# A change to a kernel

A Trainium2 kernel in raw Bass for eight cores. Each change is traced through the code before it is run; then its result is given, and at the end why.

## The inputs

From the reference program:

~~~python
D_MODEL = 1024
BATCH = 4
SEQ = 4096
DEPTH = 1
D_MIX = 2 * D_MODEL
D_POOL = D_MIX // 2
D_MLSTM = D_MIX - D_POOL
POOL_WINDOWS = (2, 4, 8, 16)
N_POOL_GROUPS = len(POOL_WINDOWS)
POOL_GROUP_DIM = D_POOL // N_POOL_GROUPS
N_HEADS = 4
HEAD_DIM = D_MLSTM // N_HEADS
QKV_BLOCK = 4
N_QKV_BLOCKS = D_MLSTM // QKV_BLOCK
CONV_WIDTH = 5
CHUNK = 128
N_DIRS = 2
EPS = 1e-6
NEG_INF = -1e30
def setup_inputs(seed: int = 0) -> dict:
    key = jax.random.key(seed)
    ks = jax.random.split(key, 20)
    nrm = jax.random.normal
    f32 = jnp.float32
    x = nrm(ks[0], (BATCH, SEQ, D_MODEL), f32)
    norm_in_g = 1.0 + 0.1 * nrm(ks[1], (DEPTH, D_MODEL), f32)
    w_in = nrm(ks[2], (DEPTH, D_MODEL, 2 * D_MIX), f32) * D_MODEL ** -0.5
    pool_w = nrm(ks[3], (DEPTH, N_POOL_GROUPS, POOL_GROUP_DIM, POOL_GROUP_DIM), f32) * POOL_GROUP_DIM ** -0.5
    pool_scale = 1.0 + 0.1 * nrm(ks[4], (DEPTH, D_POOL), f32)
    conv_w = nrm(ks[5], (DEPTH, CONV_WIDTH, D_MLSTM), f32) * CONV_WIDTH ** -0.5
    conv_b = 0.01 * nrm(ks[6], (DEPTH, D_MLSTM), f32)
    w_q = nrm(ks[7], (DEPTH, N_QKV_BLOCKS, QKV_BLOCK, QKV_BLOCK), f32) * QKV_BLOCK ** -0.5
    w_k = nrm(ks[8], (DEPTH, N_QKV_BLOCKS, QKV_BLOCK, QKV_BLOCK), f32) * QKV_BLOCK ** -0.5
    w_v = nrm(ks[9], (DEPTH, N_QKV_BLOCKS, QKV_BLOCK, QKV_BLOCK), f32) * QKV_BLOCK ** -0.5
    w_gates = nrm(ks[10], (DEPTH, N_DIRS, 3 * D_MLSTM, 2 * N_HEADS), f32) * (3 * D_MLSTM) ** -0.5
    b_i = 0.1 * nrm(ks[11], (DEPTH, N_DIRS, N_HEADS), f32)
    b_f = jnp.linspace(3.0, 6.0, N_HEADS, dtype=f32) + 0.1 * nrm(ks[12], (DEPTH, N_DIRS, N_HEADS), f32)
    b_gates = jnp.concatenate([b_i, b_f], axis=-1)
    mh_norm_w = 1.0 + 0.1 * nrm(ks[13], (DEPTH, D_MLSTM), f32)
    skip_w = 1.0 + 0.1 * nrm(ks[14], (DEPTH, D_MLSTM), f32)
    w_out = nrm(ks[15], (DEPTH, D_MIX, D_MODEL), f32) * D_MIX ** -0.5
    norm_out_g = 1.0 + 0.1 * nrm(ks[16], (D_MODEL,), f32)
    return {"x": x, "norm_in_g": norm_in_g, "w_in": w_in, "pool_w": pool_w, "pool_scale": pool_scale,
            "conv_w": conv_w, "conv_b": conv_b, "w_q": w_q, "w_k": w_k, "w_v": w_v,
            "w_gates": w_gates, "b_gates": b_gates, "mh_norm_w": mh_norm_w, "skip_w": skip_w,
            "w_out": w_out, "norm_out_g": norm_out_g}
~~~

## The kernel

This version passes the check below. Parts that the changes do not touch are left out, as marked.

~~~python
import numpy as np
import concourse.bass as bass
import concourse.mybir as mybir
from concourse.bass_utils import run_bass_kernel_spmd
F32 = mybir.dt.float32
BF16 = mybir.dt.bfloat16
AF = mybir.ActivationFunctionType
ALU = mybir.AluOpType
D = 1024
SEQ = 4096
NOWN = 2048
EPS = 1e-6
POOL_WINDOWS = (2, 4, 8, 16)
BAND_AT = [0, 130, 262, 398]
BAND_END_AT = [542, 671, 801, 933]
N_BAND = 1072
def merged(*lists):
    placed = []
    for n, elements in enumerate(lists):
        total = sum(w for w, _ in elements) or 1.0
        at = 0.0
        for j, (w, steps) in enumerate(elements):
            placed.append((at / total, n, j, steps))
            at += w
    placed.sort(key=lambda p: p[:3])
    return [s for p in placed for s in p[3]]
def x_list(tiles):
    out = []
    for x in tiles:
        ahead = [("xstat", x + 2)] if x + 2 < 32 else []
        more = [("xdma", x + 3)] if 5 <= x + 3 < 32 else []
        out.append((1.0, [("xn", x)] + ahead))
        out.append((1.0, [("xtr", x)] + more + ([("utst", x // 4)] if x % 4 == 3 and x >= 15 else [])))
    return out
# ... lines 35 to 53 left out
def kv_list(T):
    return [(0.5, [("ct", T), ("vt", T, 0)]), (0.5, [("vt", T, 1), ("va1", T)] + ([("vrst", T)] if T >= 16 else []))]
def scan_list(d, T, kv=()):
    upd = T != (31 if d == 0 else 16)
    out = [(0.6, [("S", 0, T), ("srst", T), ("ctst", T)])] + list(kv) if d == 0 else []
    def u(h):
        return [("U", d, T, h), ("X", d, T, h)] if upd else []
    def cb(h):
        return [("cb", d, T, h)] if upd else []
    def ev(h):
        return [("hf", T, h)] if d == 0 else [("ho", T, h)]
    out.append((0.8, [("B", d, T, 0)]))
    out.append((1.4, [("dn", d, T, 0)] + u(0)))
    out.append((1.4, ev(0) + ev(1) + cb(0) + u(1)))
    out.append((0.8, cb(1) + [("B", d, T, 1)]))
    out.append((1.4, [("dn", d, T, 1)] + u(2)))
    out.append((1.4, ev(2) + ev(3) + cb(2) + u(3)))
    out.append((0.1, cb(3) + ([("hfst", T)] if d == 0 and T < 30 else [])))
    return out
def b_list(b):
    out = [(2.0, [("gate", b), ("gb1", b)]), (3.5, [("gexp", b), ("gln", b)])]
    if b < 4:
        out += [(2.0, [("suf", b)]), (0.8, [("gc", b), ("gz", b)]), (1.0, [("gx", b)])]
        for T in range(4 * b, 4 * b + 4):
            out += kv_list(T)
        out.append((0.8, []))
        for h in range(4):
            out.append((1.0, [("UU", b, h), ("X1", b, h)] + ([("cb", 0, 15, h)] if b == 3 else [])))
        return out
    out += [(0.8, [("gc", b), ("gz", b)]), (1.0, [("gx", b)])]
    out += kv_list(4 * b)
    for T in range(4 * b, 4 * b + 4):
        out += scan_list(0, T, kv_list(T + 1) if T % 4 != 3 else ())
    return out
def px_elements(T):
    return [(1.75, [("px", T, 0)]), (1.75, [("px", T, 1)])]
def bulk_list(p):
    first, second = px_elements(2 * p + 1), px_elements(2 * p) if p >= 8 else []
    if p == 15:
        return first + second + [(1.75, [("mz", p, j)]) for j in range(4)]
    out = first + [(1.75, [("pz", p + 1, 0)]), (1.75, [("pz", p + 1, 1)])]
    out += [(0.35, [("band", p + 1, 0)]), (1.75, [("pz", p + 1, 2)]), (0.35, [("band", p + 1, 1)]), (1.75, [("pz", p + 1, 3)])]
    if p == 7:
        return out + [(0.35, [("band", 8, 2)]), (0.35, [("band", 8, 3)])]
    out += [(0.0, ([("wld", "out2")] if p == 14 else []) + [("ldu", p - 1)]), (0.35, [("band", p + 1, 2)]), second[0], (0.35, [("band", p + 1, 3)]), second[1]]
    return out + [(1.75, [("mz", p, j)]) for j in range(4)]
def fa_list(T):
    return [(2.5, [("bn", T)]), (2.0, [("rs", T)]), (0.5, [("nm", T)]), (2.5, [("hn", T)]), (0.5, [("sct", T)]),
            (1.5, [("hT", T), ("ymt", T)]), (5.0, [("ym", T)])]
def fb_list(T):
    return [(3.5, [("wo", T, 0), ("oo", T, 0)]), (4.5, [("wo", T, 1), ("oo", T, 1)]), (1.5, [("osq", T)]), (1.0, [("os", T)]),
            (1.0, [("outt", T), ("outst", T)])]
def fold_lists(b):
    if b == 0:
        return [(0.3, [("bdt", i)]) for i in range(32)] + [(0.3, [("fold", cc)]) for cc in range(8)] + [(0.3, [("foldev",)])]
    if b == 1:
        return [(1.5, [("aq", h), ("aqev", h)]) for h in range(2)] + [(0.5, [("ldpw",)])]
    if b == 2:
        return [(1.0, [("pws", g)]) for g in range(4)] + [(1.0, [("pfold", i)]) for i in range(4)]
    if b == 3:
        return [(1.0, [("pfold", i)]) for i in range(4, 16)]
    return []
WEIGHTS_AT = {1: [("wld", "pxT")], 2: [("wld", "pz")]}
def order():
    steps = [("xdma", x) for x in range(5)] + [("xstat", 0), ("xstat", 1)]
    steps += [s for _, e in x_list(range(0, 4)) for s in e]
    steps += [("wld", "mx")] + [("cd", j) for j in range(5)]
    steps += [s for _, e in x_list([4]) for s in e]
    for b in range(8):
        steps += WEIGHTS_AT.get(b, [])
        steps += merged(a_list(b), b_list(b - 1) if b > 0 else [], x_list([x for x in range(4 * b + 5, 4 * b + 9) if x < 32]),
                        fold_lists(b))
        if b == 7:
            steps += [("ldu", 14), ("wld", "out")]
    bulk = []
    for p in range(14, 6, -1):
        bulk += bulk_list(p)
    share = sum(w for w, _ in bulk) / 16
    steps += merged(b_list(7), bulk_list(15))
    steps += [("ldx", 30), ("ldx", 29)]
    for T in range(31, 15, -1):
        if T >= 17:
            steps += [("ldc", T - 1), ("ldqv", T - 1)]
        if T == 30:
            steps += [("ldx", 31)]
        if 16 <= T <= 28:
            steps += [("ldx", T)]
        if T == 30:
            steps += [("ldh", 29)]
        if 17 <= T <= 29:
            steps += [("ldh", T - 1)]
        part, w = [], 0.0
        while bulk and (w + bulk[0][0] / 2 <= share * 1.001 or T == 16):
            part.append(bulk.pop(0))
            w += part[-1][0]
        steps += merged(scan_list(1, T) + ([(6.0, [])] if T <= 17 else []), fa_list(T + 1) if T < 31 else [], fb_list(T + 2) if 16 < T < 30 else [], part)
    steps += merged(fa_list(16) + [(3.0, [])], fb_list(18) + fb_list(17)) + [s for _, e in fb_list(16) for s in e]
    return steps
def mm_drain(st):
    kind = st[0]
    return {"mx": ("act", "mx"),
            "conv": ("act", "conv"), "q": ("dve", "q"), "gate": ("dve", "gb1"), "gc": ("act", "gx"), "vt": ("dve", "vt"), "S": ("dve", "SR"), "px": ("act", "px"),
            "pz": ("act", "pz"), "mz": ("act", "mz"), "band": ("dve", "band"), "hT": ("dve", "ymt"), "wo": ("dve", "oo"),
            "aq": ("dve", "aqev"), "pfold": ("act", "pfold")}.get(kind)
class Plan:
    def __init__(self, steps):
        self.steps = steps
        self.nth, self.total = {}, {}
        self.use, self.freed = {}, {"mm": [], "pd": [], "bb": []}
        for st in steps:
            self.total[st[0]] = self.total.get(st[0], 0) + 1
            assert st not in self.nth, st
# ... lines 166 to 182 left out
    def take(self, ring, st, engine, drain):
        self.use[st] = len(self.freed[ring])
        self.freed[ring].append((engine, drain))
class Lane:
    def __init__(self, name, eng, sems, plan):
        self.name, self.eng, self.sems, self.plan = name, eng, sems, plan
        self.seen = {}
    def wait_ge(self, sem, n):
        if n > self.seen.get(sem, 0):
            self.eng.wait_ge(self.sems[sem], n)
            self.seen[sem] = n
    def after(self, engine, *step):
        self.wait_ge(engine + "_" + step[0], self.plan.nth[step])
class Sems(dict):
    def __init__(self, nc):
        super().__init__()
        self.nc = nc
    def __missing__(self, name):
        self[name] = self.nc.alloc_semaphore(name="s_" + name)
        return self[name]
class K:
    pass
def bank_free(pe, ring, depth, st):
    u = pe.plan.use[st]
    if u >= depth:
        engine, drain = pe.plan.freed[ring][u - depth]
        pe.after(engine, *drain)
def mm(lane, k, *st):
    return k.MM[lane.plan.use[st] % 4]
def build_program():
    nc = bass.Bass("TRN2", target_bir_lowering=False)
    k = K()
    def din(name, shape, dt=F32):
        return nc.dram_tensor(name, shape, dt, kind="ExternalInput").ap()
# ... lines 217 to 229 left out
    k.out = nc.dram_tensor("out", [NOWN, D], F32, kind="ExternalOutput").ap()
    def dscr(name, shape, dt):
        return nc.dram_tensor(name, shape, dt, kind="Internal").ap()
# ... lines 233 to 240 left out
    at = [16512]
    def area(size):
        o = at[0]
        at[0] += (size + 31) // 32 * 32
        return o
    def sb(name, shape, dt, offset):
        return nc.alloc_sbuf_tensor_at("sb_" + name, shape, dt, offset=offset)
    def fresh(name, shape, dt):
        n = 1
        for s in shape[1:]:
            n *= s
        return sb(name, shape, dt, area(n * (4 if dt == F32 else 2)))
# ... lines 253 to 255 left out
    k.WPX = fresh("w_px", [128, 8, D], BF16)
    k.WPZ = fresh("w_pz", [128, 8, D], BF16)
    k.CST = fresh("cst", [128, 3 * 128], F32)
    k.IDB = fresh("idb", [128, 128], BF16)
    k.G_OUT = fresh("g_out", [128, D], F32)
    k.BND = fresh("bnd", [128, N_BAND], BF16)
    k.SM = fresh("sm", [128, 80], F32)
    k.GA = fresh("ga", [128, 16, 8], F32)
    k.GF = fresh("gf", [128, 16, 8], F32)
    k.GD = fresh("gd", [128, 16, 8], F32)
    k.W1 = fresh("w1", [128, 4, 4], F32)
    k.DB = fresh("db", [128, 4], F32)
    k.ZG = fresh("zg", [128, 4, 16], F32)
    k.EX = fresh("ex", [128, 4, 8], F32)
    k.SPL = fresh("spl", [128, 4, 8], F32)
    k.SUF = fresh("suf", [128, 5, 4], F32)
    k.ZW = fresh("zw", [128, 4, 8], F32)
    k.MH = fresh("mh", [128, 4], F32)
    k.SSR = fresh("ssr", [128, 16], F32)
    k.SS = fresh("ss", [128, 8], F32)
    k.DN = fresh("dn", [128, 8], F32)
    k.BS = fresh("bs", [128, 4, 6], F32)
    k.MV = fresh("mv", [128, 4, 2], F32)
    k.RS = fresh("rs", [128, 12], F32)
    k.CS = [fresh(f"cs{h}", [128, 2, 257], F32) for h in range(4)]
    k.ST = [fresh(f"st{i}", [128, 4, 128], BF16) for i in range(2)]
    k.SR = fresh("sr", [128, 4, 128], BF16)
    k.JUNK = fresh("junk", [128, D], BF16)
    o_cb, o_hf = area(4 * 2 * 1056), area(12352)
    k.CB = [[sb(f"cb{i}_{h}", [128, 2, 257], BF16, o_cb + (i * 4 + h) * 1056) for h in range(4)] for i in range(2)]
# ... lines 286 to 305 left out
    k.HN = sb("hn", [128, D], BF16, o + 14336)
# ... lines 307 to 331 left out
    k.OO = [sb(f"oo{i}", [128, D], F32, o + i * 4096) for i in range(2)] + [sb("oo2", [128, D], F32, o_oo2)]
# ... lines 333 to 336 left out
    k.MM = [nc.alloc_psum_tensor(f"ps_mm{i}", [128, 512], F32) for i in range(4)]
    k.BB = nc.alloc_psum_tensor("ps_bb", [128, 2, 512], F32)
    k.PD = nc.alloc_psum_tensor("ps_pd", [128, 2, 512], F32)
    k.LF, k.LR, k.ONES = [k.CST[:, i * 128:(i + 1) * 128] for i in range(3)]
    k.CONVB, k.WN, k.SKIP, k.CW, k.GBIAS = k.SM[:, 0:8], k.SM[:, 8:16], k.SM[:, 16:24], k.SM[:, 24:64], k.SM[:, 64:80]
    sems = Sems(nc)
    plan = Plan(order())
    sp_program(Lane("sp", nc.sync, sems, plan), k)
    pool_program(Lane("pool", nc.gpsimd, sems, plan), k)
    act_program(Lane("act", nc.scalar, sems, plan), k)
    dve_program(Lane("dve", nc.vector, sems, plan), k)
    pe_program(Lane("pe", nc.tensor, sems, plan), k)
    for i in range(3):
        nc.sync.wait_ge(sems[f"outst{i}"], 16 * len([T for T in range(16, 32) if T % 3 == i]))
    return nc
def nth_of(T, ring):
    return len([t for t in range(16, T + 1) if t % ring == T % ring])
def sp_program(sp, k):
    s, e = sp.sems, sp.eng
    for kind, *a in sp.plan.steps:
        if kind == "xdma":
            x = a[0]
            if x >= 5:
# ... lines 360 to 397 left out
        elif kind == "ct":
            T = a[0]
# ... lines 400 to 406 left out
        elif kind == "ctst":
            T = a[0]
            sp.wait_ge(f"ct{T % 4}", 16 * (T // 4 + 1))
            e.dma_start(out=k.CT_s[T - 16, :, :], in_=k.CT[T % 4][:]).then_inc(s[f"ctst{T % 4}"], 16)
        elif kind == "srst":
            T = a[0]
            sp.after("dve", "SR", 0, T)
            e.dma_start(out=k.SR_s[T - 16, :, :].rearrange("p (h t) -> p h t", t=128), in_=k.SR[:, :, :]).then_inc(s["srst"], 16)
        elif kind == "vrst":
            T = a[0]
# ... lines 417 to 420 left out
        elif kind == "hfst":
            T = a[0]
            sp.after("act", "hf", T, 3)
            e.dma_start(out=k.HF_s[T - 16, :, :], in_=k.HF[T % 2][:]).then_inc(s[f"hfst{T % 2}"], 16)
        elif kind == "ldpw":
            sp.after("pe", "aq", 1)
            e.dma_start(out=k.PWF[:, :, :], in_=k.pool_w.rearrange("(k p) d -> p k d", p=128)).then_inc(s["c_pw"], 16)
            e.dma_start(out=k.SCL[:], in_=k.bcast[:, 2 * D:3 * D]).then_inc(s["c_pw"], 16)
            e.dma_start(out=k.G_OUT[:], in_=k.bcast[:, D:2 * D]).then_inc(s["c_gout"], 16)
        elif kind == "ldu":
            p = a[0]
# ... lines 432 to 446 left out
        elif kind == "ldc":
            T = a[0]
# ... lines 449 to 455 left out
            sp.wait_ge(f"cst{b % 2}", 16 * ((b - 4) // 2 + 1))
            e.dma_start(out=k.C3[T % 3][:, :, :], in_=k.C_s[b - 4, :, i * 1024:(i + 1) * 1024].rearrange("p (c q) -> p c q", q=128)).then_inc(s[f"ldc{T % 3}"], 16)
        elif kind == "ldqv":
            T = a[0]
# ... lines 460 to 464 left out
            sp.wait_ge(f"qst{b % 2}", 16 * ((b - 4) // 2 + 1))
            e.dma_start(out=k.Q3[T % 2][:, :, :], in_=k.Q_s[b - 4, :, i * 1024:(i + 1) * 1024].rearrange("p (c q) -> p c q", q=128)).then_inc(s[f"ldqv{T % 2}"], 16)
            sp.after("pe", "U", 0, 30, 3)
            if T <= 29:
                sp.after("pe", "U", 1, T + 2, 3)
            sp.wait_ge(f"vrst{T % 2}", 16 * nth_of(T, 2))
            e.dma_start(out=k.VA3[T % 2][:, :, :], in_=k.VAR_s[T - 16, :, :].rearrange("p (h e) -> p h e", e=257)).then_inc(s[f"ldqv{T % 2}"], 16)
            sp.after("pe", "vt", 31, 1)
            sp.after("dve", "xn", 31)
            sp.wait_ge(f"ctst{T % 4}", 16 * (T // 4 - 3))
            e.dma_start(out=k.CT3[T % 2][:], in_=k.CT_s[T - 16, :, :]).then_inc(s[f"ldqv{T % 2}"], 16)
            sp.wait_ge("srst", 16 * (T - 15))
            e.dma_start(out=k.ST[T % 2][:, :, :], in_=k.SR_s[T - 16, :, :].rearrange("p (h t) -> p h t", t=128)).then_inc(s[f"ldqv{T % 2}"], 16)
        elif kind == "ldh":
            T = a[0]
# ... lines 480 to 487 left out
            sp.wait_ge(f"hfst{T % 2}", 16 * nth_of(T, 2))
            e.dma_start(out=k.HF3[(31 - T) % 3][:], in_=k.HF_s[T - 16, :, :]).then_inc(s[f"ldh{(31 - T) % 3}"], 16)
        elif kind == "ldx":
            T = a[0]
# ... lines 492 to 495 left out
                sp.wait_ge("ctst0", 64)
                sp.wait_ge("ctst1", 64)
            elif T == 29:
                sp.after("pe", "vt", 31, 1)
                sp.after("pe", "gate", 7)
                sp.after("pe", "conv", 7, 7)
            else:
                sp.wait_ge(f"outst{T % 3}", 16 * ldx_nth(T + 3))
            e.dma_start(out=k.OO[T % 3][:], in_=k.xl[T * 128:(T + 1) * 128, :]).then_inc(s[f"ldx{T % 3}"], 16)
        elif kind == "outst":
            T = a[0]
            sp.after("dve", "outt", T)
            e.dma_start(out=k.out[(T - 16) * 128:(T - 15) * 128, :], in_=k.OO[T % 3][:]).then_inc(s[f"outst{T % 3}"], 16)
def ct_free(lane, T):
    if T < 20:
        lane.after("pe", "UU", T // 4 - 1 if T < 16 else 3, 3)
    else:
        lane.after("pe", "U", 0, T - 4, 3)
        lane.wait_ge(f"ctst{T % 4}", 16 * ((T - 4) // 4 - 3))
def c_of(lane, k, T):
    if T == 31:
        lane.after("act", "conv", 7, 7)
        return k.CTB[1][:, 3, :, :]
    lane.wait_ge(f"ldc{T % 3}", 16 * (ldx_nth(T) - (1 if T % 3 == 1 else 0)))
    return k.C3[T % 3]
def qv_of(lane, k, T):
    if T == 31:
        lane.after("dve", "q", 7, 7)
        lane.after("dve", "vt", 31, 1)
        lane.after("pool", "va1", 31)
        lane.after("dve", "SR", 0, 31)
        lane.wait_ge("ct3", 128)
        return k.QTB[1][:, 3, :, :], k.VAR[1], k.CT[3], k.SR
    lane.wait_ge(f"ldqv{T % 2}", 64 * ((31 - T) // 2 + (1 - T % 2)))
    return k.Q3[T % 2], k.VA3[T % 2], k.CT3[T % 2], k.ST[T % 2]
def ldx_nth(T):
    return len([t for t in range(T, 32) if t % 3 == T % 3])
def xt_of(x):
    return x if x in (3, 4) else x % 3
def xt_nth(x):
    return len([t for t in range(x + 1) if xt_of(t) == xt_of(x)])
def transposed(x):
    return f"tr{x % 2}", 16 * sum(2 if t >= 4 and t % 4 == 0 else 1 for t in range(x % 2, x + 1, 2))
def wait_u(lane, x):
    lane.wait_ge(*transposed(x))
    if x >= 1:
        lane.wait_ge(*transposed(x - 1))
def pool_program(pool, k):
    s, e = pool.sems, pool.eng
    w_in_v = k.w_in.rearrange("(kc p) c -> p kc c", p=128)
    e.dma_start(out=k.IDB[:], in_=k.ident[:, :], max_dma_last_dim=4096).then_inc(s["c_idb"], 16)
    load_w_mx(pool, k, w_in_v, 0)
    e.memset(k.MH[:], -0.5).then_inc(s["pool_mh"], 1)
    e.memset(k.SUF[:, 3, :], 0.0).then_inc(s["pool_suf3"], 1)
    pool.wait_ge("pool_mh", 1)
    for kind, *a in pool.plan.steps:
        if kind == "xstat":
            x = a[0]
            c = (x % 4) * 4
            pool.after("act", "xstat", x)
            if x >= 4:
                pool.after("dve", "xn", x - 4)
            e.tensor_scalar(out=k.SSR[:, c + 1:c + 2], in0=k.SSR[:, c:c + 1], scalar1=1.0 / D, scalar2=EPS,
                            op0=ALU.mult, op1=ALU.add).then_inc(s["pool_xms"], 1)
            pool.wait_ge("pool_xms", x + 1)
            e.tensor_tensor(out=k.SSR[:, c + 2:c + 3], in0=k.SSR[:, c + 1:c + 2], in1=k.MH[:, 0:1],
                            op=ALU.pow).then_inc(s["pool_xstat"], 1)
        elif kind == "cd":
            j = a[0]
            pool.wait_ge("c_idb", 16)
            pool.wait_ge("c_sm", 16)
            e.tensor_tensor(out=k.CD[:, j * 8:(j + 1) * 8, :], in0=k.IDB[:, :].unsqueeze(1).broadcast_to([128, 8, 128]),
                            in1=k.CW[:, j * 8:(j + 1) * 8].unsqueeze(2).broadcast_to([128, 8, 128]), op=ALU.mult).then_inc(s["pool_cd"], 1)
        elif kind == "edge":
            if a[0] == 0:
# ... lines 571 to 584 left out
        elif kind == "suf":
# ... lines 586 to 589 left out
            e.tensor_copy(out=k.SUF[:, 2, :], in_=k.SPL[:, 3, 0:4])
            e.tensor_tensor(out=k.SUF[:, 1, :], in0=k.SPL[:, 2, 0:4], in1=k.SPL[:, 3, 0:4], op=ALU.add).then_inc(s["pool_sufs"], 1)
            pool.wait_ge("pool_sufs", n + 1)
            e.tensor_tensor(out=k.SUF[:, 0, :], in0=k.SPL[:, 1, 0:4], in1=k.SUF[:, 1, :], op=ALU.add).then_inc(s["pool_sufs"], 1)
            pool.wait_ge("pool_sufs", n + 2)
            e.tensor_tensor(out=k.SUF[:, 4, :], in0=k.SPL[:, 0, 0:4], in1=k.SUF[:, 0, :], op=ALU.add).then_inc(s["pool_suf"], 1)
        elif kind == "va1":
            T = a[0]
# ... lines 598 to 609 left out
        elif kind == "wld":
# ... lines 611 to 624 left out
            else:
# ... lines 626 to 631 left out
                else:
                    pool.wait_ge("utst1", 80)
                    pool.after("pe", "pz", 15, 3)
                    pool.after("pe", "mz", 15, 3)
                    parts = ((4, 9),)
                for k0, k1 in parts:
                    e.dma_start(out=k.WO[:, k0:k1, :], in_=w_out_v[:, k0:k1, :], max_dma_last_dim=4096).then_inc(s["c_wo"], 16)
        elif kind == "rs":
            T = a[0]
            pool.after("dve", "bn", T)
            if T < 31:
                pool.after("act", "hn", T + 1)
            n = 31 - T
            e.tensor_scalar_add(out=k.RS[:, 0:4], in0=k.MV[:, :, 1], scalar1=EPS).then_inc(s["pool_rs1"], 1)
            pool.wait_ge("pool_rs1", n + 1)
            e.tensor_tensor(out=k.RS[:, 4:8], in0=k.RS[:, 0:4], in1=k.MH[:, 0:4], op=ALU.pow).then_inc(s["pool_rs"], 1)
        elif kind == "sct":
            T = a[0]
            c = c_of(pool, k, T)
            if T == 31:
                pool.wait_ge("cst1", 32)
            e.tensor_tensor(out=c[:, :, :], in0=c[:, :, :], in1=k.SKIP.unsqueeze(2).broadcast_to([128, 8, 128]),
                            op=ALU.mult).then_inc(s["pool_sct"], 1)
        elif kind == "ym":
            T = a[0]
            p, t = T // 2, (T % 2) * 128
            pool.after("pool", "sct", T)
            pool.after("dve", "ymt", T)
            e.tensor_tensor(out=k.TT[:, :, :], in0=k.TT[:, :, :], in1=c_of(pool, k, T)[:, :, :], op=ALU.add).then_inc(s["pool_tadd"], 1)
            pool.wait_ge("pool_tadd", 32 - T)
            pool.after("act", "mz", p, 3)
            if T <= 29:
                pool.after("pe", "wo", T + 2, 1)
            else:
                pool.after("pe", "B", 0, 31, 1)
                pool.wait_ge("qst1", 32)
            e.tensor_tensor(out=k.YM[T % 2][:, :, :], in0=k.TT[:, :, :], in1=k.SMZ[p % 2][:, :, t:t + 128], op=ALU.mult).then_inc(s["pool_ym"], 1)
        elif kind == "os":
            T = a[0]
            n = 31 - T
            pool.after("act", "osq", T)
            if T < 31:
                pool.after("dve", "outt", T + 1)
            e.tensor_scalar(out=k.SS[:, 1:2], in0=k.SS[:, 0:1], scalar1=1.0 / D, scalar2=EPS,
                            op0=ALU.mult, op1=ALU.add).then_inc(s["pool_os1"], 1)
            pool.wait_ge("pool_os1", n + 1)
            e.tensor_tensor(out=k.SS[:, 2:3], in0=k.SS[:, 1:2], in1=k.MH[:, 0:1], op=ALU.pow).then_inc(s["pool_os"], 1)
def load_w_mx(pool, k, w_in_v, j):
    pool.eng.dma_start(out=k.WMX[:, :, j * 256:(j + 1) * 256], in_=w_in_v[:, :, 2 * D + j * 256:2 * D + (j + 1) * 256],
                       max_dma_last_dim=4096).then_inc(pool.sems[f"c_wmx{j}"], 16)
def vaf_free(lane, T):
    if 4 <= T < 20:
        lane.after("pe", "UU", T // 4 - 1 if T < 16 else 3, 3)
    elif T >= 20:
        lane.after("pe", "B", 0, T - 4, 1)
        lane.after("pe", "U", 0, T - 4, 3)
def var_free(lane, T):
    if T >= 18:
        lane.wait_ge(f"vrst{T % 2}", 16 * nth_of(T - 2, 2))
    else:
        lane.after("pe", "gc", 3)
        lane.after("pe", "pfold", 15)
def act_program(act, k):
    s, e = act.sems, act.eng
    for kind, *a in act.plan.steps:
        if kind == "xstat":
# ... lines 698 to 702 left out
            if x >= 1:
                act.after("act", "xstat", x - 1)
            e.activation(out=k.JUNK[:], in_=k.XT[xt_of(x)][:], func=AF.Square, accum_out=k.SSR[:, c:c + 1]).then_inc(s["act_xstat"], 1)
        elif kind == "mxh":
            cc = a[0]
            act.after("pe", "mxh", cc)
            e.activation(out=k.MXT[0][:, cc, 2:4], in_=k.BB[:, cc % 2, 0:2], func=AF.Copy).then_inc(s["act_mxh"], 1)
        elif kind == "mx":
            b, cc = a
# ... lines 712 to 717 left out
            n = 510 if b == 7 else 512
            e.activation(out=k.MXT[b % 2][:, cc, 4:4 + n], in_=mm(act, k, kind, *a)[:, 0:n], func=AF.Copy).then_inc(s["act_mx"], 1)
        elif kind == "conv":
            b, cc = a
            act.after("pe", "conv", b, cc)
            act.wait_ge("c_sm", 16)
            if b >= 2:
                act.after("pe", "gate", b - 2)
                act.wait_ge("ct3", 16 * (b - 1))
            if b >= 6:
                act.after("pe", "S", 0, 4 * (b - 2) + 3)
# ... lines 729 to 731 left out
        elif kind == "gexp":
            b = a[0]
            act.after("dve", "gb1", b)
            e.activation(out=k.EX[:, :, :], in_=k.ZG[:, :, 8:16], func=AF.Exp, scale=-1.0).then_inc(s["act_gexp"], 1)
        elif kind == "gln":
            b = a[0]
            act.after("act", "gexp", b)
            e.activation(out=k.SPL[:, :, :], in_=k.EX[:, :, :], func=AF.Ln, bias=1.0).then_inc(s["act_gln"], 1)
        elif kind == "gx":
            b = a[0]
            GP = mm(act, k, "gc", b)
            act.after("dve", "gz", b)
            if b < 4:
# ... lines 745 to 748 left out
                e.activation(out=k.W1[:, :, :], in_=k.ZW[:, :, 0:4], func=AF.Exp)
                e.activation(out=k.DB[:], in_=GP[:, 16:20], func=AF.Exp, scale=-1.0).then_inc(s["act_gx"], 1)
            else:
                o = 4 * (b - 4)
# ... lines 753 to 757 left out
        elif kind == "cb":
            d, T, h = a
            if T == 15:
                act.after("dve", "X1", 3, h)
                act.after("pe", "pfold", 15)
                e.activation(out=k.CB[1][h][:, :, :], in_=k.CS[h][:, :, :], func=AF.Copy).then_inc(s["act_cb"], 1)
                continue
            act.after("dve", "X", d, T, h)
# ... lines 766 to 784 left out
        elif kind == "px":
# ... lines 786 to 789 left out
            else:
                act.after("pe", "band", (T + 4) // 2, 3)
            e.activation(out=k.PX[T % 5][:, half * 512:(half + 1) * 512], in_=mm(act, k, kind, *a)[:], func=AF.Copy).then_inc(s["act_px"], 1)
        elif kind == "pz":
            p, j = a
# ... lines 795 to 799 left out
            e.activation(out=k.SPZ[j % 2][:, :, :], in_=mm(act, k, kind, *a)[:].rearrange("p (c t) -> p c t", t=256),
                         func=AF.Silu).then_inc(s["act_pz"], 1)
        elif kind == "mz":
            p, j = a
            act.after("pe", "mz", p, j)
            if p >= 14:
                act.after("pe", "S", 0, 27)
                act.after("pe", "q", 6, 7)
                act.after("pe", "gate", 6)
                act.wait_ge("cst0", 32)
            else:
                act.after("pool", "ym", 2 * (p + 2))
            e.activation(out=k.SMZ[p % 2][:, 2 * j:2 * j + 2, :], in_=mm(act, k, kind, *a)[:].rearrange("p (c t) -> p c t", t=256),
                         func=AF.Silu).then_inc(s["act_mz"], 1)
        elif kind == "pfold":
            i = a[0]
            act.after("pe", "pfold", i)
            e.activation(out=k.WPX[:, i // 2, (i % 2) * 512:(i % 2 + 1) * 512], in_=mm(act, k, kind, i)[:], func=AF.Copy).then_inc(s["act_pfold"], 1)
        elif kind == "hn":
            T = a[0]
            act.after("dve", "nm", T)
            if T < 31:
                act.after("pe", "hT", T + 1)
            else:
                act.after("pe", "q", 7, 7)
            for h in range(4):
                op = e.activation(out=k.HN[:, h * 256:(h + 1) * 256], in_=k.HF3[(31 - T) % 3][:, h * 256:(h + 1) * 256], func=AF.Identity,
                                  scale=k.RS[:, 4 + h:5 + h], bias=k.RS[:, 8 + h:9 + h])
            op.then_inc(s["act_hn"], 1)
        elif kind == "osq":
            T = a[0]
            act.after("dve", "oo", T, 1)
            if T < 31:
                act.after("pool", "os", T + 1)
                act.after("act", "osq", T + 1)
            e.activation(out=k.JUNK[:], in_=k.OO[T % 3][:], func=AF.Square, accum_out=k.SS[:, 0:1]).then_inc(s["act_osq"], 1)
def wait_ut_free(lane, x):
    b = x // 4
    if b == 2:
        lane.after("pe", "mxh", 7)
    elif b > 2:
        lane.after("pe", "mx", b - 2, 7)
    if b >= 5:
        lane.wait_ge(f"utst{b % 2}", {5: 16, 6: 32, 7: 48}[b])
def dve_program(dve, k):
    s, e = dve.sems, dve.eng
    for kind, *a in dve.plan.steps:
        if kind == "xn":
# ... lines 848 to 854 left out
            e.scalar_tensor_tensor(out=k.XN[x % 2][:], in0=k.XT[xt_of(x)][:], scalar=k.SSR[:, c + 2:c + 3], in1=k.G_IN[:],
                                   op0=ALU.mult, op1=ALU.mult).then_inc(s["dve_xn"], 1)
        elif kind == "bdt":
            i = a[0]
            dve.wait_ge("c_w4", 32)
            dst = k.BDT[:, i, :] if i < 24 else k.BDV[:, i - 24, :]
            e.tensor_tensor(out=dst.rearrange("p (n q) -> p n q", q=4), in0=k.W4[:, i, :].unsqueeze(1).broadcast_to([128, 32, 4]),
                            in1=k.BMASK[:, :, :], op=ALU.mult).then_inc(s["dve_bdt"], 1)
        elif kind == "foldev":
            dve.after("pe", "fold", 7)
            e.tensor_copy(out=k.WF[:, :, :], in_=k.PD[:, 0, 0:256].rearrange("p (k q) -> p k q", q=16)).then_inc(s["dve_foldev"], 1)
        elif kind == "aqev":
            h = a[0]
            dve.after("pe", "aq", h)
            e.tensor_scalar(out=k.AQ[:, 4 * h:4 * h + 4, :], in0=mm(dve, k, "aq", h)[:].rearrange("p (c q) -> p c q", q=128),
                            scalar1=1.0 / 16, scalar2=None, op0=ALU.mult).then_inc(s["dve_aqev"], 1)
        elif kind == "pws":
            g = a[0]
            dve.wait_ge("c_pw", 32)
            dve.after("pe", "aq", 1)
            e.tensor_tensor(out=k.PWS[:, 2 * g:2 * g + 2, :], in0=k.PWF[:, 2 * g:2 * g + 2, :],
                            in1=k.SCL[:, g * 256:(g + 1) * 256].unsqueeze(1).broadcast_to([128, 2, 256]), op=ALU.mult).then_inc(s["dve_pws"], 1)
        elif kind == "q":
            b, cc = a
# ... lines 879 to 886 left out
        elif kind == "gb1":
# ... lines 888 to 891 left out
            e.tensor_tensor(out=k.ZG[:, :, :], in0=mm(dve, k, "gate", b)[:, 0:64].rearrange("p (t g) -> p t g", g=16),
                            in1=k.GBIAS.unsqueeze(1).broadcast_to([128, 4, 16]), op=ALU.add).then_inc(s["dve_gb1"], 1)
        elif kind == "gz":
            b = a[0]
            GP = mm(dve, k, "gc", b)
# ... lines 897 to 934 left out
        elif kind == "S":
# ... lines 936 to 941 left out
            e.tensor_tensor(out=k.ST[T % 2][:, :, :], in0=scores, in1=k.LF.unsqueeze(1).broadcast_to([128, 4, 128]),
                            op=ALU.mult).then_inc(s["dve_S"], 1)
            dve.wait_ge("srst", 16 * (T - 16))
            e.tensor_tensor(out=k.SR[:, :, :], in0=scores, in1=k.LR.unsqueeze(1).broadcast_to([128, 4, 128]),
                            op=ALU.mult).then_inc(s["dve_SR"], 1)
        elif kind == "dn":
            d, T, j = a
# ... lines 949 to 954 left out
            dve.wait_ge("dve_dn1", 2 * n - 1)
            e.scalar_tensor_tensor(out=dn, in0=den, scalar=-1.0, in1=dn, op0=ALU.mult, op1=ALU.max).then_inc(s["dve_dn1"], 1)
            dve.wait_ge("dve_dn1", 2 * n)
            e.reciprocal(out=k.DN[:, 4 + 2 * j:6 + 2 * j], in_=k.DN[:, 2 * j:2 * j + 2]).then_inc(s["dve_dn"], 1)
# ... lines 959 to 976 left out
        elif kind == "ho":
            T, h = a
            HF = k.HF3[(31 - T) % 3]
# ... lines 980 to 982 left out
            else:
                dve.wait_ge(f"ldh{(31 - T) % 3}", 16 * ((31 - T) // 3 + (1 if T % 3 == 2 else 0)))
            e.scalar_tensor_tensor(out=HF[:, h * 256:(h + 1) * 256], in0=k.BB[:, h % 2, 0:256], scalar=k.DN[:, 4 + h:5 + h],
                                   in1=HF[:, h * 256:(h + 1) * 256], op0=ALU.mult, op1=ALU.add).then_inc(s["dve_ho"], 1)
        elif kind == "bn":
            T = a[0]
            HF = k.HF3[(31 - T) % 3]
            dve.after("dve", "ho", T, 3)
            if T < 31:
                dve.after("dve", "nm", T + 1)
            for h in range(4):
                op = e.bn_stats(out=k.BS[:, h, :], in_=HF[:, h * 256:(h + 1) * 256])
            op.then_inc(s["dve_bns"], 1)
            dve.wait_ge("dve_bns", 32 - T)
            for h in range(4):
                op = e.bn_aggr(out=k.MV[:, h, :], in_=k.BS[:, h, :])
            op.then_inc(s["dve_bn"], 1)
        elif kind == "nm":
            T = a[0]
            dve.after("pool", "rs", T)
            e.scalar_tensor_tensor(out=k.RS[:, 8:12], in0=k.MV[:, :, 0], scalar=-1.0, in1=k.RS[:, 4:8],
                                   op0=ALU.mult, op1=ALU.mult).then_inc(s["dve_nm"], 1)
        elif kind == "ymt":
            T = a[0]
            dve.after("pe", "hT", T)
            if T < 31:
                dve.after("pool", "ym", T + 1)
            else:
                dve.after("pe", "vt", 31, 1)
                dve.after("pe", "gate", 7)
                dve.after("pe", "conv", 7, 7)
            e.tensor_tensor(out=k.TT[:, :, :], in0=mm(dve, k, "hT", T).bitcast(BF16).rearrange("p (c q) -> p c q", q=128),
                            in1=k.WN.unsqueeze(2).broadcast_to([128, 8, 128]), op=ALU.mult).then_inc(s["dve_ymt"], 1)
        elif kind == "band":
            p, j = a
            dve.after("pe", "band", p, j)
            dve.after("act", "pz", p, j)
            if p >= 14:
                dve.after("pe", "B", 0, 27, 1)
# ... lines 1022 to 1024 left out
            else:
                dve.after("pe", "wo", 2 * (p + 3), 1)
            e.tensor_tensor(out=k.YPT[ypt_of(p)][:, 2 * j:2 * j + 2, :], in0=mm(dve, k, kind, *a)[:].rearrange("p (c t) -> p c t", t=256),
                            in1=k.SPZ[j % 2][:, :, :], op=ALU.mult).then_inc(s["dve_band"], 1)
        elif kind == "oo":
            T, half = a
            cols = slice(half * 512, (half + 1) * 512)
            dve.after("pe", "wo", T, half)
            dve.wait_ge(f"ldx{T % 3}", 16 * ldx_nth(T))
            e.tensor_tensor(out=k.OO[T % 3][:, cols], in0=mm(dve, k, "wo", T, half)[:], in1=k.OO[T % 3][:, cols], op=ALU.add).then_inc(s["dve_oo"], 1)
        elif kind == "outt":
            T = a[0]
            dve.after("pool", "os", T)
            dve.after("dve", "oo", T, 1)
            dve.after("act", "osq", T)
            dve.wait_ge("c_gout", 16)
            e.scalar_tensor_tensor(out=k.OO[T % 3][:], in0=k.OO[T % 3][:], scalar=k.SS[:, 2:3], in1=k.G_OUT[:],
                                   op0=ALU.mult, op1=ALU.mult).then_inc(s["dve_outt"], 1)
def ypt_of(p):
    return (15 - p) % 3
def u_of(lane, k, p):
    if p == 15:
        wait_u(lane, 31)
        return k.UT[1][:, :, 256:512]
    lane.wait_ge(f"ldu{p % 2}", 16 * ((15 - p) // 2 + (1 if p % 2 == 0 else 0)))
    return k.UTP[p % 2]
def pe_program(pe, k):
    s, e = pe.sems, pe.eng
    for st in pe.plan.steps:
        kind, a = st[0], st[1:]
# ... lines 1055 to 1232 left out
        elif kind in ("pz", "mz"):
# ... lines 1234 to 1244 left out
        elif kind == "band":
# ... lines 1246 to 1251 left out
            for c2 in range(2):
                cc = 2 * j + c2
                o = c2 * 256
                def part(t, lo, hi, col):
                    return e.matmul(ps[:, o + lo:o + hi], lhsT=k.PX[t % 5][:, cc * 128:(cc + 1) * 128], rhs=k.BND[:, col:col + hi - lo],
                                    start=(c2 == 0 and t == 2 * p), stop=(c2 == 1 and t == 2 * p - 1), skip_group_check=True)
# ... lines 1258 to 1265 left out
        elif kind == "hT":
            T = a[0]
# ... lines 1268 to 1303 left out
def _pvec(v):
    return np.ascontiguousarray(np.asarray(v, np.float32).reshape(-1, 128).T)
_CACHE = {}
def _prep_inputs(x, norm_in_g, w_in, pool_w, pool_scale, conv_w, conv_b, w_q, w_k, w_v, w_gates, b_gates,
# ... lines 1308 to 1321 left out
    bcast = np.concatenate([np.tile(v[None, :], (128, 1)) for v in (f(norm_in_g)[0], f(norm_out_g), f(pool_scale)[0])], 1)
    maps = []
    for core in range(8):
        b, half = core // 2, core % 2
# ... lines 1326 to 1333 left out
        small = np.concatenate([_pvec(f(conv_b)[0]), _pvec(f(mh_norm_w)[0]), _pvec(f(skip_w)[0]), _pvec(cw.reshape(-1)),
                                np.tile(bias16[None, :], (128, 1))], 1)
# ... lines 1336 to 1348 left out
    for core in range(8):
        b, half = core // 2, core % 2
# ... lines 1351 to 1357 left out
~~~

## The check

Each version is built for the chip and then run in the instruction-level simulator with its race detector on. The run must end, and the outputs must be finite and agree with the reference within bounds. A version can fail by a data race, a semaphore race, a deadlock, NaN or inf, wrong values, a read of memory that it has not written, or a refusal by the build. The simulator fills memory that was never written with NaN and refuses most reads of bytes that still belong to an earlier tile.

## Change 1, to the kernel above

~~~diff
--- before.py
+++ after.py
@@ -98,11 +98,27 @@
     out += [(0.0, ([("wld", "out2")] if p == 14 else []) + [("ldu", p - 1)]), (0.35, [("band", p + 1, 2)]), second[0], (0.35, [("band", p + 1, 3)]), second[1]]
     return out + [(1.75, [("mz", p, j)]) for j in range(4)]
 def fa_list(T):
-    return [(2.5, [("bn", T)]), (2.0, [("rs", T)]), (0.5, [("nm", T)]), (2.5, [("hn", T)]), (0.5, [("sct", T)]),
-            (1.5, [("hT", T), ("ymt", T)]), (5.0, [("ym", T)])]
+    return [(2.5, [("sct", T), ("bn", T)]), (2.5, [("rs", T)]), (4.2, [("hn", T)]), (1.5, [("hT", T), ("ymt", T)]), (5.0, [("ym", T)])]
 def fb_list(T):
     return [(3.5, [("wo", T, 0), ("oo", T, 0)]), (4.5, [("wo", T, 1), ("oo", T, 1)]), (1.5, [("osq", T)]), (1.0, [("os", T)]),
             (1.0, [("outt", T), ("outst", T)])]
+def last_tiles(bulk):
+    pieces = [s for _, e in bulk for s in e]
+    assert sorted(pieces) == sorted([("px", 15, i) for i in range(2)] + [(n, 8, j) for n in ("pz", "band") for j in range(4)]), pieces
+    placed = [(0.0, [("ldx", 17), ("ldh", 16)])]
+    for T, at in ((17, (0.1, 1.2, 2.8, 4.6, 5.8, 7.2, 8.4)), (16, (9.2, 10.0, 10.3, 11.8, 12.6, 13.0, 14.0))):
+        placed += [(t, e) for t, (_, e) in zip(at, scan_list(1, T))]
+    for T, at in ((18, (0.0, 2.0, 4.0, 6.3, 11.0)), (17, (9.0, 10.5, 12.5, 15.0, 18.2)), (16, (14.6, 17.0, 19.5, 22.5, 24.0))):
+        placed += [(t, e) for t, (_, e) in zip(at, fa_list(T))]
+    for T, at in ((19, (2.0, 7.0, 10.5, 12.2, 14.0)), (18, (19.5, 23.0, 27.0, 27.2, 29.0)), (17, (26.8, 30.4, 34.2, 34.4, 36.5))):
+        placed += [(t, e) for t, (_, e) in zip(at, fb_list(T))]
+    placed += [(14.1, [("ldx", 16)])]
+    placed += [(t, [("px", 15, i)]) for i, t in enumerate((0.3, 5.0))]
+    placed += [(t, [("pz", 8, j)]) for j, t in enumerate((10.3, 12.0, 14.2, 16.5))]
+    placed += [(t, [("band", 8, j)]) for j, t in enumerate((13.6, 16.0, 18.3, 18.8))]
+    placed += [(34.0, [("wo", 16, 0), ("oo", 16, 0), ("osqh", 0), ("osh",)]), (37.5, [("wo", 16, 1), ("oo", 16, 1), ("osqh", 1), ("os", 16)])]
+    placed += [(40.0, [("outth", 0), ("outsth", 0), ("outth", 1), ("outsth", 1)])]
+    return [s for _, e in sorted(placed, key=lambda p: p[0]) for s in e]
 def fold_lists(b):
     if b == 0:
         return [(0.3, [("bdt", i)]) for i in range(32)] + [(0.3, [("fold", cc)]) for cc in range(8)] + [(0.3, [("foldev",)])]
@@ -131,23 +147,22 @@
     share = sum(w for w, _ in bulk) / 16
     steps += merged(b_list(7), bulk_list(15))
     steps += [("ldx", 30), ("ldx", 29)]
-    for T in range(31, 15, -1):
-        if T >= 17:
-            steps += [("ldc", T - 1), ("ldqv", T - 1)]
+    for T in range(31, 16, -1):
+        steps += [("ldc", T - 1), ("ldqv", T - 1)]
+        if T == 17:
+            steps += last_tiles(bulk)
+            break
         if T == 30:
-            steps += [("ldx", 31)]
-        if 16 <= T <= 28:
+            steps += [("ldx", 31), ("ldh", 29)]
+        if T <= 28:
             steps += [("ldx", T)]
-        if T == 30:
-            steps += [("ldh", 29)]
-        if 17 <= T <= 29:
+        if T <= 29:
             steps += [("ldh", T - 1)]
         part, w = [], 0.0
-        while bulk and (w + bulk[0][0] / 2 <= share * 1.001 or T == 16):
+        while bulk and w + bulk[0][0] / 2 <= share * 1.001:
             part.append(bulk.pop(0))
             w += part[-1][0]
-        steps += merged(scan_list(1, T) + ([(6.0, [])] if T <= 17 else []), fa_list(T + 1) if T < 31 else [], fb_list(T + 2) if 16 < T < 30 else [], part)
-    steps += merged(fa_list(16) + [(3.0, [])], fb_list(18) + fb_list(17)) + [s for _, e in fb_list(16) for s in e]
+        steps += merged(scan_list(1, T), fa_list(T + 1) if T < 31 else [], fb_list(T + 2) if T < 30 else [], part)
     return steps
 def mm_drain(st):
     kind = st[0]
@@ -270,7 +285,7 @@
     k.SPL = fresh("spl", [128, 4, 8], F32)
     k.SUF = fresh("suf", [128, 5, 4], F32)
     k.ZW = fresh("zw", [128, 4, 8], F32)
-    k.MH = fresh("mh", [128, 4], F32)
+    k.MH = fresh("mh", [128, 8], F32)
     k.SSR = fresh("ssr", [128, 16], F32)
     k.SS = fresh("ss", [128, 8], F32)
     k.DN = fresh("dn", [128, 8], F32)
@@ -347,7 +362,7 @@
     dve_program(Lane("dve", nc.vector, sems, plan), k)
     pe_program(Lane("pe", nc.tensor, sems, plan), k)
     for i in range(3):
-        nc.sync.wait_ge(sems[f"outst{i}"], 16 * len([T for T in range(16, 32) if T % 3 == i]))
+        nc.sync.wait_ge(sems[f"outst{i}"], 16 * len([T for T in range(16, 32) if T % 3 == i]) + (16 if i == 1 else 0))
     return nc
 def nth_of(T, ring):
     return len([t for t in range(16, T + 1) if t % ring == T % ring])
@@ -502,6 +517,11 @@
             else:
                 sp.wait_ge(f"outst{T % 3}", 16 * ldx_nth(T + 3))
             e.dma_start(out=k.OO[T % 3][:], in_=k.xl[T * 128:(T + 1) * 128, :]).then_inc(s[f"ldx{T % 3}"], 16)
+        elif kind == "outsth":
+            half = a[0]
+            cols = slice(half * 512, (half + 1) * 512)
+            sp.after("dve", "outth", half)
+            e.dma_start(out=k.out[0:128, cols], in_=k.OO[1][:, cols]).then_inc(s["outst1"], 16)
         elif kind == "outst":
             T = a[0]
             sp.after("dve", "outt", T)
@@ -545,9 +565,10 @@
     w_in_v = k.w_in.rearrange("(kc p) c -> p kc c", p=128)
     e.dma_start(out=k.IDB[:], in_=k.ident[:, :], max_dma_last_dim=4096).then_inc(s["c_idb"], 16)
     load_w_mx(pool, k, w_in_v, 0)
-    e.memset(k.MH[:], -0.5).then_inc(s["pool_mh"], 1)
+    e.memset(k.MH[:, 0:4], -0.5).then_inc(s["pool_mh"], 1)
+    e.memset(k.MH[:, 4:8], -1.0).then_inc(s["pool_mh"], 1)
     e.memset(k.SUF[:, 3, :], 0.0).then_inc(s["pool_suf3"], 1)
-    pool.wait_ge("pool_mh", 1)
+    pool.wait_ge("pool_mh", 2)
     for kind, *a in pool.plan.steps:
         if kind == "xstat":
             x = a[0]
@@ -643,8 +664,11 @@
                 pool.after("act", "hn", T + 1)
             n = 31 - T
             e.tensor_scalar_add(out=k.RS[:, 0:4], in0=k.MV[:, :, 1], scalar1=EPS).then_inc(s["pool_rs1"], 1)
-            pool.wait_ge("pool_rs1", n + 1)
-            e.tensor_tensor(out=k.RS[:, 4:8], in0=k.RS[:, 0:4], in1=k.MH[:, 0:4], op=ALU.pow).then_inc(s["pool_rs"], 1)
+            e.tensor_tensor(out=k.RS[:, 8:12], in0=k.MV[:, :, 0], in1=k.MH[:, 4:8], op=ALU.mult).then_inc(s["pool_rs1"], 1)
+            pool.wait_ge("pool_rs1", 2 * n + 2)
+            e.tensor_tensor(out=k.RS[:, 4:8], in0=k.RS[:, 0:4], in1=k.MH[:, 0:4], op=ALU.pow).then_inc(s["pool_rs2"], 1)
+            pool.wait_ge("pool_rs2", n + 1)
+            e.tensor_tensor(out=k.RS[:, 8:12], in0=k.RS[:, 8:12], in1=k.RS[:, 4:8], op=ALU.mult).then_inc(s["pool_rs"], 1)
         elif kind == "sct":
             T = a[0]
             c = c_of(pool, k, T)
@@ -666,6 +690,19 @@
                 pool.after("pe", "B", 0, 31, 1)
                 pool.wait_ge("qst1", 32)
             e.tensor_tensor(out=k.YM[T % 2][:, :, :], in0=k.TT[:, :, :], in1=k.SMZ[p % 2][:, :, t:t + 128], op=ALU.mult).then_inc(s["pool_ym"], 1)
+        elif kind == "osh":
+            pool.after("act", "osqh", 0)
+            e.tensor_scalar(out=k.SS[:, 6:7], in0=k.SS[:, 4:5], scalar1=1.0 / D, scalar2=EPS,
+                            op0=ALU.mult, op1=ALU.add).then_inc(s["pool_osh"], 1)
+        elif kind == "os" and a[0] == 16:
+            pool.after("act", "osqh", 1)
+            pool.after("dve", "outt", 17)
+            e.tensor_scalar(out=k.SS[:, 7:8], in0=k.SS[:, 5:6], scalar1=1.0 / D, scalar2=None, op0=ALU.mult).then_inc(s["pool_os1"], 1)
+            pool.after("pool", "osh")
+            pool.wait_ge("pool_os1", 16)
+            e.tensor_tensor(out=k.SS[:, 1:2], in0=k.SS[:, 6:7], in1=k.SS[:, 7:8], op=ALU.add).then_inc(s["pool_os1"], 1)
+            pool.wait_ge("pool_os1", 17)
+            e.tensor_tensor(out=k.SS[:, 2:3], in0=k.SS[:, 1:2], in1=k.MH[:, 0:1], op=ALU.pow).then_inc(s["pool_os"], 1)
         elif kind == "os":
             T = a[0]
             n = 31 - T
@@ -817,7 +854,7 @@
             e.activation(out=k.WPX[:, i // 2, (i % 2) * 512:(i % 2 + 1) * 512], in_=mm(act, k, kind, i)[:], func=AF.Copy).then_inc(s["act_pfold"], 1)
         elif kind == "hn":
             T = a[0]
-            act.after("dve", "nm", T)
+            act.after("pool", "rs", T)
             if T < 31:
                 act.after("pe", "hT", T + 1)
             else:
@@ -826,6 +863,12 @@
                 op = e.activation(out=k.HN[:, h * 256:(h + 1) * 256], in_=k.HF3[(31 - T) % 3][:, h * 256:(h + 1) * 256], func=AF.Identity,
                                   scale=k.RS[:, 4 + h:5 + h], bias=k.RS[:, 8 + h:9 + h])
             op.then_inc(s["act_hn"], 1)
+        elif kind == "osqh":
+            half = a[0]
+            cols = slice(half * 512, (half + 1) * 512)
+            act.after("dve", "oo", 16, half)
+            act.after("act", "osq", 17)
+            e.activation(out=k.JUNK[:, cols], in_=k.OO[1][:, cols], func=AF.Square, accum_out=k.SS[:, 4 + half:5 + half]).then_inc(s["act_osqh"], 1)
         elif kind == "osq":
             T = a[0]
             act.after("dve", "oo", T, 1)
@@ -989,7 +1032,7 @@
             HF = k.HF3[(31 - T) % 3]
             dve.after("dve", "ho", T, 3)
             if T < 31:
-                dve.after("dve", "nm", T + 1)
+                dve.after("pool", "rs", T + 1)
             for h in range(4):
                 op = e.bn_stats(out=k.BS[:, h, :], in_=HF[:, h * 256:(h + 1) * 256])
             op.then_inc(s["dve_bns"], 1)
@@ -997,11 +1040,6 @@
             for h in range(4):
                 op = e.bn_aggr(out=k.MV[:, h, :], in_=k.BS[:, h, :])
             op.then_inc(s["dve_bn"], 1)
-        elif kind == "nm":
-            T = a[0]
-            dve.after("pool", "rs", T)
-            e.scalar_tensor_tensor(out=k.RS[:, 8:12], in0=k.MV[:, :, 0], scalar=-1.0, in1=k.RS[:, 4:8],
-                                   op0=ALU.mult, op1=ALU.mult).then_inc(s["dve_nm"], 1)
         elif kind == "ymt":
             T = a[0]
             dve.after("pe", "hT", T)
@@ -1032,6 +1070,14 @@
             dve.after("pe", "wo", T, half)
             dve.wait_ge(f"ldx{T % 3}", 16 * ldx_nth(T))
             e.tensor_tensor(out=k.OO[T % 3][:, cols], in0=mm(dve, k, "wo", T, half)[:], in1=k.OO[T % 3][:, cols], op=ALU.add).then_inc(s["dve_oo"], 1)
+        elif kind == "outth":
+            half = a[0]
+            cols = slice(half * 512, (half + 1) * 512)
+            dve.after("pool", "os", 16)
+            dve.after("dve", "oo", 16, half)
+            dve.after("act", "osqh", half)
+            e.scalar_tensor_tensor(out=k.OO[1][:, cols], in0=k.OO[1][:, cols], scalar=k.SS[:, 2:3], in1=k.G_OUT[:, cols],
+                                   op0=ALU.mult, op1=ALU.mult).then_inc(s["dve_outth"], 1)
         elif kind == "outt":
             T = a[0]
             dve.after("pool", "os", T)
~~~

### Trace

Step 1. Hunks in order.
- `fa_list`: `sct` moves to the front beside `bn`, and `nm` goes.
- `last_tiles`: hand placement for the scans of T=17 and 16, plus `fa` 18..16, `fb` 19..16 and the rest of `bulk`.
- `order`: the loop now stops at 17 and calls `last_tiles`.
- `MH` grows from 4 to 8 columns, with a second memset and a wait for 2.
- The end wait on `outst1` gains 16.
- `outsth`, `osh`, `osqh`, `outth`: tile 16 finishes in halves, using `SS` columns 4..7.
- `rs`: Pool now computes `RS[8:12]`, with a new semaphore `pool_rs2`.
- `hn` and `bn` wait on `pool rs` instead of `dve nm`, and the `nm` block is removed.

Step 2. Does the assertion in `last_tiles` hold? One p block from 14 to 8 weighs 12·1.75 + 4·0.35 = 22.4, and p=7 weighs 11.9. The total is 168.7, so `share` is 10.544 and the limit is 10.554. In trip T=31, four bigs, a small, a big and a small make 9.45. The next big is taken because 9.45 + 0.875 = 10.325, giving 11.2, and the 0.0 element is then refused. In trip T=30, from that element on, the sum reaches 9.45 before the last `mz` and ends at 11.2. Each block takes exactly two trips, so seven blocks fill T=31..18. The remainder is `px 15`, `pz 8` and `band 8`, as asserted.

Step 3. Are the new `rs` counts right? `pool_rs1` rises twice per tile, and `2 * n + 2` is 2 at T=31, 18 at T=23 and 32 at T=16. `pool_rs2` is waited at n+1, which is 1, 9 and 16. The last multiply therefore sees both `RS[8:12]` and `RS[4:8]` completed. Overwriting `RS` for tile T is held by `pool.after("act", "hn", T + 1)`. `MV` is held by `dve.after("pool", "rs", T + 1)`. The operands are all fp32 in SBUF, legal for Pool, and `MH[:, 4:8]` is filled before the wait for 2. This part closes.

Step 4. Does removing `nm` lose a wait for `hn`? `hn` waits `pool rs T`, which waited `dve bn T`, which waited `ho T 3`. HF3 and both RS ranges are ordered, so nothing is lost for `hn`.

Step 5. What did the move of `sct` lose? In the old list, Pool ran `rs T` before `sct T`. `rs 31` waits `dve bn 31`, which waits `ho 31 3`, which needs PE's `B 1 31`. PE, whose matmuls complete in program order, had by then passed every step of `b_list(7)` printed ahead of the reverse scan. The new list puts `sct` before `rs`, so Pool no longer has that wait ahead of `sct`.

For T ≤ 30 the target is `k.C3[T % 3]`, a reload meant for this tail, and `c_of` waits its `ldc`. For T=31, though, `c_of` returns `k.CTB[1][:, 3, :, :]`, and `sct` multiplies it in place: `e.tensor_tensor(out=c[:, :, :], in0=c[:, :, :], ...`.

Step 6. Who else reads that slice of CTB? The write block of `conv` is partly left out, but these guards before refilling buffer b % 2 are printed: `act.after("pe", "gate", b - 2)`, `act.wait_ge("ct3", 16 * (b - 1))` and, for b ≥ 6, `act.after("pe", "S", 0, 4 * (b - 2) + 3)`. So the conv output of block b is read at least by `gate b`, by the `ct` DMAs of its tiles and by `S` of its tiles. For block 7 these readers include `gate 7`, the `ct` of tile 31 (`ct3` reaching 128) and `S 0 31`.

Step 7. What does `sct 31` wait for now? `c_of` gives `lane.after("act", "conv", 7, 7)`, and the branch gives `pool.wait_ge("cst1", 32)`. The first shows that the slice was written. The second shows that the stores of C for blocks 5 and 7 landed. Neither names `gate 7`, `ct3` or `S 0 31`. The `qv_of` waits, such as `lane.wait_ge("ct3", 128)`, are not called by `sct`.

Step 8. Could Pool's own order supply the guard? `sct 31` is in the trip T=30. At position 0.0 the merge order is `B 1 30 0`, then `sct 31` and `bn 31`, and only then `wld out2`, since it sits in list 3. So the waits of `out2` on `pe pz 15 3` and `pe mz 15 3` come after `sct`.

Between `S 0 31` and `sct 31` there is no Pool step. The rest of `scan_list(0, 31)`, `bulk_list(15)` and the whole trip T=31 hold none. The last printed Pool step before is `va1 31`, carried by `kv_list(31)` inside `scan_list(0, 30)`, ahead of `S 0 31` in the plan. Its body is left out; its helpers `vaf_free` and `var_free` reach only `B 0 27`, `U 0 27` and a `vrst`. `wld out` stands before `b_list(7)`.

Step 9. Could the `cst1` wait imply it? The `cst` step belongs to no printed list, and `b_list` has none. `a_list`, left out, is merged before `b_list(7)`, where `gate 7` and `S 0 31` stand. A store of conv output needs `conv`, not later PE reads. Pool can therefore be released after that store, while PE has yet to work through block 7's gates and four forward scan tiles. The Trainium skill's overview says that engines run in parallel and synchronise only through semaphores, so the position in the plan orders nothing across engines. The write of `CTB[1][:, 3]` and PE's read in `S 0 31` are unordered.

Step 10. Remaining places. `pool_os1` is 15 after tile 17, so 16 and 17 are right for tile 16. `outst1` has five full tiles (80) and two halves (32), which equals 96 + 16. `ldx 16` waits 16·5 = 80 at `outst1`, and it follows `outst 19` at 14.0. `outth` has its `os 16`, `oo` and `osqh` waits, and `c_gout` was already waited by earlier `outt`. The zip lengths 7, 5 and 5 match. `os 16` waits `outt 17` before rewriting `SS[:, 2:3]`. These close.

Step 11. One fault stands: `sct 31` scales the conv tile in place without ordering after its forward readers, since the `rs` wait that covered it now follows. The race needs no unlucky schedule. Scaled data could also give wrong scores, but the race detector should meet the unordered pair first. The leftover doubt is the unseen wait list of `va1`. The forecast is a data race on CTB.

Verdict before the run: it fails with a data race (chance of passing: 8 in 100).

### Result

The version failed with a data race.

~~~text
RaceCondition: Single-core race (core 0)
READ(sb_ctb1_126) without proper synchronization with prior op WRITE(sb_ctb1_126) which is Pool instruction #161, but this READ is only synchronized with Pool instructions through #158. The current op is SDMA packets on HWDGE queue of SP (qSPDynamicHW) engines 0,1,2,3,4,5,6,7,8,9,10,11,12,13,14,15 (#189 on engine 0).
Prior Instruction I-1160 :  PL TensorTensor out=[dt.bfloat16@sb_ctb1_126_set+3072:[[4096, 128], [1, 1024]]] in=[dt.bfloat16@sb_ctb1_126_set+3072:[[4096, 128], [1, 1024]], dt.float32@sb_sm_51_set+16:[[80, 128], [1, 8], [0, 128]]] op=AluOpType.mult  update:S[s_pool_sct]++1
Current Instruction I-545 :  SP DmaTransposeAnt out=[dt.bfloat16@sb_ct3_145_set:[[1024, 128], [128, 8], [1, 128]]] in=[dt.bfloat16@sb_ctb1_126_set+3072:[[4096, 128], [1, 1024]]] tile_src_rows=16 tile_src_cols=128  update:S[s_ct3]+=16
~~~

## Trying a fix

Steps 7 and 9 found it: Pool's #161, `sct` 31, scales `CTB[1][:, 3]`; SP's I-545 is the `ct3` transpose reading it. Waits for `ct3` at 128 and `S 0 31` are due. Separately, `osqh 0` at 34.0 awaits `osq 17`, placed later at 34.2: a deadlock on ACT.

~~~diff
--- before.py
+++ after.py
@@ -117,5 +117,5 @@
     placed += [(t, [("pz", 8, j)]) for j, t in enumerate((10.3, 12.0, 14.2, 16.5))]
     placed += [(t, [("band", 8, j)]) for j, t in enumerate((13.6, 16.0, 18.3, 18.8))]
-    placed += [(34.0, [("wo", 16, 0), ("oo", 16, 0), ("osqh", 0), ("osh",)]), (37.5, [("wo", 16, 1), ("oo", 16, 1), ("osqh", 1), ("os", 16)])]
+    placed += [(34.3, [("wo", 16, 0), ("oo", 16, 0), ("osqh", 0), ("osh",)]), (37.5, [("wo", 16, 1), ("oo", 16, 1), ("osqh", 1), ("os", 16)])]
     placed += [(40.0, [("outth", 0), ("outsth", 0), ("outth", 1), ("outsth", 1)])]
     return [s for _, e in sorted(placed, key=lambda p: p[0]) for s in e]
@@ -674,4 +674,6 @@
             c = c_of(pool, k, T)
             if T == 31:
+                pool.after("pe", "S", 0, 31)
+                pool.wait_ge("ct3", 128)
                 pool.wait_ge("cst1", 32)
             e.tensor_tensor(out=c[:, :, :], in0=c[:, :, :], in1=k.SKIP.unsqueeze(2).broadcast_to([128, 8, 128]),
~~~

Eight transposes bring `ct3` to 128, and `S 0 31` follows `gate 7` on PE, so all printed readers precede the scaling. `S 0 31` and the `ct` of tile 31 stand ahead of `sct 31` in the plan and need no Pool step from `sct 31` on, so the waits close no cycle. At 34.3 `osqh 0` follows `osq 17`, and `osh` still precedes `os 17` at 34.4. The main risk is a guard in left-out lines that leaned on the old order of `rs` and `sct`. Chance of passing: 84 in 100.

The patched version passed the check.

The run shows that the race is gone and the build and run end; the patched version was not run on a chip. The waits cure the fault. They give up starting `sct 31` before `S 0 31`, and `osqh 0` moves after `osq 17`. No run tested the 34.3 hunk or the `S 0 31` wait alone. That `S` reads this slice rests on the guards of `conv`, as its own lines are left out.

## Why change 1 failed

The deciding rule is in the Trainium skill's overview: engines synchronise only through semaphores, and unsynced access to one memory is a hazard. Before the change, Pool's `rs 31` came first and waited through `bn 31` for `ho 31 3`. That is a result of the reverse scan, which in PE's order follows `S 0 31`. `qv_of` for tile 31 also holds `wait_ge("ct3", 128)`, so the transpose was likely finished by then; the PE lines that call it are left out.

The second fault has its own rule: an engine runs its stream in order, so a wait for a count that a later step of the same stream raises never ends. Both `osqh 0` and `osq 17` are ACT steps.

A chip could transpose scaled data, so it could be harmed too; that was not run there.

The trace in hindsight. The forecast of a data race on CTB was right. Steps 5 to 7 decided it: the lost `rs` wait, the in-place write, and no wait on `ct3`.

Step 9 names "PE's read in `S 0 31`"; the reported reader is the tile-31 transpose, which step 6 had listed. The PE pair is likely, not shown.

Step 11, "One fault stands", is false: there are two. `("osqh", 0)` sits at 34.0 and runs `act.after("act", "osq", 17)`, while `osq 17` sits at 34.2. The race was reported first; the deadlock was not run. The patched version places `osqh 0` at 34.3.

Step 8 rested on left-out lines for `va1` and `wld`; the result settles that neither ordered this pair.

Step 9's "PE has yet to work through block 7's gates" probably overstates Pool's lead. By step 8 Pool first runs `va1 31`, from `scan_list(0, 30)`. If that calls `var_free`, as its name suggests, it waits for `vrst` of tile 29, whose `vt 29` follows `gate 7` in the plan.

To carry over. When a step that writes in place is moved ahead of one that waited, list every reader of the old bytes, DMAs included, and find the wait that covers each. When steps are placed by hand, check that no engine waits for a step placed later on its own stream.
